# A change to a kernel

A Trainium2 kernel in Tile. Each change is traced through the code before it is run; then its result is given, and at the end why.

## The inputs

From the reference program:

~~~python
D_MODEL = 1024
BATCH = 1
SEQ = 512
DEPTH = 1
HEAD_DIM = 64
FOX_HEADS = 8
NSA_HEADS = 8
NSA_KV_HEADS = 2
CMP_BLOCK = 32
CMP_STRIDE = 16
CMP_HIDDEN = 256
SLC_BLOCK = 64
SLC_TOPK = 16
WINDOW = 512
Q_BLOCK = 128
N_GROUPS = 4
EXPERTS_PER_GROUP = 4
N_EXPERTS = N_GROUPS * EXPERTS_PER_GROUP
TOP_K_IN_GROUP = 2
D_EXPERT = 512
RMS_EPS = 1e-6
NEG_INF = -1e30
FORCE_SCORE = 1e4
FOX_W = FOX_HEADS * HEAD_DIM
NSA_W = NSA_HEADS * HEAD_DIM
NSA_KV_W = NSA_KV_HEADS * HEAD_DIM
IN_COLS = (FOX_W, FOX_W, FOX_W, FOX_HEADS,
           NSA_W, NSA_KV_W, NSA_KV_W, NSA_KV_W, NSA_KV_W, NSA_KV_W, NSA_KV_W, 3 * NSA_HEADS,
           D_MODEL, D_MODEL)
D_IN = sum(IN_COLS)
A_HEADS = 8
A_HEAD_DIM = 64
A_WIDTH = A_HEADS * A_HEAD_DIM
DECAY_LORA = 64
ICLR_LORA = 64
DECAY_SCALE = 0.6065306597
GN_EPS = 64e-5
B_HEADS = 8
QK_NOPE_DIM = 64
QK_ROPE_DIM = 32
V_HEAD_DIM = 64
Q_LORA_RANK = 256
KV_LORA_RANK = 128
B_WIDTH = B_HEADS * V_HEAD_DIM
ROPE_THETA = 10000.0
NORM_EPS = 1e-6
def setup_inputs(seed=0):
    out = dict(first_inputs(seed))
    for name, value in second_inputs(seed + 1).items():
        if name != "x":
            out[name + "_2"] = value
    return out
def setup_inputs(seed=0):
    import zlib
    import numpy as np
    out = dict(_drawn_inputs(seed))
    spreads = {}
    factors = {'fox_q_g': 6.794,
     'fox_k_g': 3.632,
     'nsa_q_g': 7.496,
     'nsa_k_g': 5.155,
     'b_router': 8.0,
     'b_gate_2': 23.002,
     'k_k_2': 47.704,
     'gn_bias_2': 57.281,
     'g_q_2': 8.0,
     'g_kv_2': 6.847,
     'w0_2': 3.307,
     'w_decay_up_2': 5.807,
     'w_iclr_up_2': 2.775,
     'k_a_2': 8.0,
     'gn_gain_2': 8.0}
    for name, (base, spread) in spreads.items():
        noise = np.random.default_rng([zlib.crc32(name.encode()), seed]).standard_normal(out[name].shape)
        drawn = base * np.exp(spread * noise) if base else spread * noise
        out[name] = __import__('jax').numpy.asarray(drawn.astype(out[name].dtype))
    for name, factor in factors.items():
        out[name] = (out[name] * factor).astype(out[name].dtype)
    return out
~~~

## The kernel

This version passes the check below. Parts that the changes do not touch are left out, as marked.

~~~python
import math
from contextlib import ExitStack
import numpy as np
import concourse.bass as bass
import concourse.tile as tile
from concourse import mybir
from concourse._compat import with_exitstack
FT = mybir.dt.float32
FR = mybir.dt.float32r
F16 = mybir.dt.float16
BF = mybir.dt.bfloat16
I32 = mybir.dt.int32
AF = mybir.ActivationFunctionType
OP = mybir.AluOpType
# ... lines 15 to 17 left out
S = 512
# ... lines 19 to 25 left out
LA, LH, CX, GE = (4,6,3,2)
# ... lines 27 to 32 left out
class Ctx:
    def __init__(self, tc, es):
        self.tc, self.nc, self.es = tc, tc.nc, es
        self.cst = es.enter_context(tc.tile_pool(name="cst", bufs=1))
        self.sm = None
        self.turn, self.share = 0, SHARE
        self.cv = {}
        self.ps = es.enter_context(tc.tile_pool(name="ps", bufs=1, space=PSUM))
        self.dram = es.enter_context(tc.tile_pool(name="dr", bufs=1, space=DRAM))
        self.wp = None
    def bank(self, tag, shape, dt=FT):
        bufs = {"mm": 2, "s": 2, "pt": 2, "pv": 1, "x": 1}[tag]
        return self.ps.tile(shape, dt, name=tag, tag=tag, bufs=bufs)
# ... lines 46 to 61 left out
        for _ in range(3):
# ... lines 63 to 69 left out
    def split(self, hi, lo, src, scale=1.0):
        nc = self.nc
        nc.scalar.activation(hi, src, AF.Copy, scale=scale)
# ... lines 73 to 100 left out
        for _, f in loads + products:
# ... lines 102 to 105 left out
        ws, bank = [], {}
# ... lines 107 to 126 left out
    def silu2_to_dram(self, pool, dst, scale=lambda i: 0.5):
# ... lines 128 to 144 left out
    def merge(self, pool, tag, x, w, gd, md, mix, mh, ml):
        nc = self.nc
        late = []
        for c0 in (0, 512):
# ... lines 149 to 153 left out
            def turn(i, k0, m):
                pt = self.bank("pt", [128, 4, 128])
                for k in range(4):
                    nc.tensor.transpose(pt[:, k], m[:, 128 * k:128 * k + 128], self.ident)
                ts = slice(128 * i, 128 * i + 128)
                self.split(mh[:, k0:k0 + 4, ts], ml[:, k0:k0 + 4, ts], pt, 0.5)
# ... lines 160 to 176 left out
        for _, f in loads[:first]:
# ... lines 178 to 197 left out
        for _, f in products[-8:]:
# ... lines 199 to 204 left out
        ps = self.bank("pt", [128, S])
# ... lines 206 to 209 left out
    def constants(self):
# ... lines 211 to 213 left out
        self.ident = cst.tile([128, 128], FT)
        nc.vector.tensor_scalar(self.ident, relf, 0.0, None, op0=OP.is_equal)
# ... lines 216 to 219 left out
    def vectors(self, spec, bank="pt"):
# ... lines 221 to 234 left out
        pt = self.bank(bank, [128, S])
        nc.tensor.transpose(pt[:, :total], rows, self.ident[:total, :total])
        cv = self.cst.tile([128, total], FT, name="cvec")
        nc.vector.tensor_copy(cv, pt[:, :total])
        self.cv |= {k: cv[:, a:b] for k, (a, b) in cols.items()}
class Fill:
# ... lines 241 to 257 left out
    def pull(self, time):
        self.debt += time
        while self.steps and self.debt > 0:
            _, t, f = self.steps.pop(0)
            self.debt -= t
            f()
# ... lines 264 to 267 left out
class Attention:
# ... lines 269 to 274 left out
    def pair(self, two, gcol, name, bufs):
        c, nc = self.c, self.c.nc
        pt = c.bank("x", [128, S])
        for i in range(NT):
            nc.tensor.transpose(pt[:, 128 * i:128 * i + 128], two[:, i].rearrange("p a b -> p (a b)"), c.ident)
        hi = self.pool.tile([128, S], FR, name=name + "h", bufs=bufs)
        lo = self.pool.tile([128, S], FR, name=name + "l", bufs=bufs)
        c.split(hi, lo, pt, gcol)
        return hi, lo
# ... lines 284 to 295 left out
    def values(self, z, nh, pool, name):
        c, nc = self.c, self.c.nc
        mx = c.sm.tile([128, 1], FT, name="vmx")
        nc.vector.tensor_reduce(mx, z, axis=AX.XY, op=OP.max, apply_absolute_value=True)
        ma = c.sm.tile([128, 1], FT, name="vma")
        nc.gpsimd.partition_all_reduce(ma, mx, 128, bass.bass_isa.ReduceOp.max)
        nc.vector.tensor_scalar(ma, ma, 1e-30, None, op0=OP.max)
        sc = c.sm.tile([128, 1], FT, name="vsc")
        nc.vector.reciprocal(sc, ma)
        nc.vector.tensor_scalar(sc, sc, PSC, None, op0=OP.mult)
        back = c.sm.tile([128, 1], FT, name=name + "b", bufs=1)
        nc.vector.tensor_scalar(back, ma, 1.0 / PSC, None, op0=OP.mult)
        vh = pool.tile([128, NT, nh, 65], F16, name=name + "h", bufs=1)
        vl = pool.tile([128, NT, nh, 65], F16, name=name + "l", bufs=1)
        nc.gpsimd.memset(vh[:, :, :, 64:], 1.0)
        nc.gpsimd.memset(vl[:, :, :, 64:], 0.0)
        z = z.rearrange("p i (h d) -> p i h d", d=64)
        nc.scalar.activation(vh[:, :, :, :64], z, AF.Copy, scale=sc)
        nc.vector.scalar_tensor_tensor(vl[:, :, :, :64], z, sc, vh[:, :, :, :64], op0=OP.mult, op1=OP.subtract)
        return vh, vl, back
    def run(self, jobs, fill, rate, hooks=()):
# ... lines 317 to 371 left out
        pt = c.bank("pt", [128, S])
# ... lines 373 to 379 left out
    def _values(self, live, u, n, tiles, jobs):
        c, nc, tc = self.c, self.c.nc, self.c.tc
        _, v, done = jobs[n]
# ... lines 383 to 407 left out
def _head_norm(c, z, w, name, scr_pool):
    nc = c.nc
    nh = w // 64
    ss = c.sm.tile([128, NT, nh], FT, name="hn" + name, bufs=1)
    for i in range(NT):
        sq = scr_pool.tile([128, 512], FT, name="t", bufs=2)
# ... lines 414 to 416 left out
def first_mixer(c, I, at, hh, hl):
    nc, tc = c.nc, c.tc
    w_in = I["w_in"][0]
    A = Attention(c, at)
# ... lines 421 to 446 left out
    pt = c.bank("x", [128, S])
# ... lines 448 to 454 left out
        for _, f in steps[a][1][8 * i + k0:8 * i + k0 + 4]:
            f()
    def turn(i, q):
        pt = c.bank("pt", [128, 4, 128])
        for k in range(4):
            nc.tensor.transpose(pt[:, k], x[i][:, 512 * q + 128 * k:512 * q + 128 * k + 128], c.ident)
        nc.vector.tensor_mul(xgs[i % 2][:, 512 * q:512 * q + 512].rearrange("p (k n) -> p k n", k=4), pt,
                             gain[:, 4 * q:4 * q + 4, None].to_broadcast([128, 4, 128]))
# ... lines 463 to 513 left out
    def values():
        fx["v"] = A.values(z["zv"], 8, at, "vf")
    def norm(name):
        fx[name] = _head_norm(c, z["z" + name], 512, name, at)
    def fox(h):
        def scale():
            if h % 2 == 0:
                hs = slice(64 * h, 64 * h + 128)
# ... lines 522 to 541 left out
    def turn(i):
        if i == 0:
            ot.extend(at.tile([128, 4, S], FR, name="oah", tag=t, bufs=1) for t in ("kv", "b2"))
        c.token_T(z["zq"], ot[0], [ot[1][:, k] for k in range(4)], i)
# ... lines 546 to 579 left out
    fill = Fill(jobs, c.part_bufs)
# ... lines 581 to 585 left out
    pt = c.bank("pt", [128, NT, 32])
# ... lines 587 to 589 left out
    nc.scalar.activation(gt, gt, AF.Exp, scale=-1.0)
# ... lines 591 to 597 left out
    nc.scalar.activation(sp, sp, AF.Exp, scale=-1.0)
# ... lines 599 to 624 left out
def _compress(c, I, A, at, which, kv, cols, fill):
# ... lines 626 to 636 left out
    pt = c.bank("x", [128, S])
    for i in range(NT):
        nc.tensor.transpose(pt[:, 128 * i:128 * i + 128], kv[:, i, cols:cols + 128], c.ident)
    for g in range(2):
        gs = slice(64 * g, 64 * g + 64)
# ... lines 642 to 650 left out
    ps = c.bank("x", [128, 512])
# ... lines 652 to 663 left out
    nc.scalar.activation(hid, hid, AF.Tanh, scale=math.sqrt(2.0 / math.pi))
# ... lines 665 to 667 left out
    pt = c.bank("x", [128, 2, 64])
# ... lines 669 to 671 left out
class Nsa:
# ... lines 673 to 696 left out
    def keys(self, I, A, kv, fill):
        c, nc, at = self.c, self.c.nc, self.at
        pt = _compress(c, I, A, at, "k", kv, 0, fill)
# ... lines 700 to 704 left out
        ps = c.bank("x", [128, 512])
# ... lines 706 to 708 left out
        ss = c.sm.tile([64, 1], FT, name="kcs")
# ... lines 710 to 715 left out
        for g in range(2):
            gs = slice(64 * g, 64 * g + 64)
            c.split(self.kch[gs, 96:128], self.kcl[gs, 96:128], pk[gs, 32 * g:32 * g + 32], c.cv["nsa_k"][gs])
    def values(self, I, A, kv, fill):
        c, nc, at = self.c, self.c.nc, self.at
        hid = c.sm.tile([128, 2, 64], FT, name="hidh")
        nc.vector.tensor_copy(hid, _compress(c, I, A, at, "v", kv, 128, fill))
        w = A.weights(I["cmp_v_w2"][0], 64)
        for g in range(2):
            rh = at.tile([128, 2, 4, 32], FR, name="rh", tag="ph", bufs=2)
            rl = at.tile([128, 2, 4, 32], FR, name="rl", tag="pl", bufs=2)
            c.split(rh, rl, hid[:, :, None, 32 * g:32 * g + 32].to_broadcast([128, 2, 4, 32]))
            fill.pull((3.0, 1.0)[g])
            ps = c.bank("x", [128, 512])
            for k in range(2):
                c.mm3(ps[:, :64], rh[:, k].rearrange("p a b -> p (a b)"), rl[:, k].rearrange("p a b -> p (a b)"),
                      *w[k], k == 0, k == 1)
            for j in range(4):
                js = slice(32 * j, 32 * j + 32)
                c.split(self.vch[js, g, j], self.vcl[js, g, j], ps[js, :64])
    slopes = [2.0 ** -(h + 1.0) for h in range(8)]
    def start(self, A, proj, gt):
# ... lines 738 to 743 left out
        def norm(name, z, c0, w):
            self.r[name] = _head_norm(c, proj[z][:, :, c0:c0 + w], w, name, at)
        def values(b, z, c0):
            v = A.values(proj[z][:, :, c0:c0 + 128], 2, at, "vsw"[b::2])
            g = self.gt[:, :, :, b + 1]
            nc.vector.tensor_scalar(g, g, v[2], None, op0=OP.mult)
            self.v[b] = v[:2]
        return [gates, lambda: norm("n", "nq", 0, 512), lambda: norm("s", "kv", 256, 128), lambda: values(0, "kv", 384),
                lambda: norm("w", "kw", 0, 128), lambda: values(1, "kw", 128)]
    def jobs(self, A, out):
        c, nc, at = self.c, self.c.nc, self.at
        al, self.K, self.Q, two = {}, {}, {}, {}
        def keys(b):
            z = (self.z["kv"][:, :, 256:384], self.z["kw"][:, :, :128])[b]
            return A.scaled(z.rearrange("p i (a d) -> p i a d", a=2), self.r["sw"[b]])
# ... lines 759 to 761 left out
        def job(h, b):
            g, r = h // 4, h % 4
            def scale():
# ... lines 765 to 768 left out
            def turn():
                if r == 0:
                    self.Q[2 * g + b] = A.pair(two["q"], c.cv["nsa_q"], "q", 4)
# ... lines 772 to 789 left out
    def compressed(self, g):
        c, nc, at = self.c, self.c.nc, self.at
        gs = slice(64 * g, 64 * g + 64)
# ... lines 793 to 821 left out
        def turn():
            p = v["st"][:, 1]
            v["p"] = at.tile([128, 2, S], FR, name="pc", tag="vfh", bufs=1)
            pt = c.bank("x", [128, S])
            for i in range(NT):
                nc.tensor.transpose(pt[:, 128 * i:128 * i + 128], p[:, 128 * i:128 * i + 128], c.ident)
            c.split(v["p"][:, 0], v["p"][:, 1], pt)
        def values(i):
            ph, pl = v["p"][:, 0], v["p"][:, 1]
            ts = slice(128 * i, 128 * i + 128)
            pv = c.bank("x", [128, 4, 64])
            c.mm3(pv.rearrange("p a b -> p (a b)"), ph[:, ts], pl[:, ts], self.vch[:, g].rearrange("p a b -> p (a b)"),
                  self.vcl[:, g].rearrange("p a b -> p (a b)"), True, True)
            tmp = at.tile([128, 4, 64], FT, name="tmp", bufs=2)
            nc.vector.tensor_mul(tmp, pv, v["rs"][:, i, :, None].to_broadcast([128, 4, 64]))
            o = self.ob[:, i, 256 * g:256 * g + 256].rearrange("p (a b) -> p a b", b=64)
            nc.gpsimd.tensor_add(o, o, tmp)
# ... lines 839 to 843 left out
        def emit(i, ps, q=q):
# ... lines 845 to 850 left out
        for _, f in loads:
            f()
        for n, (_, f) in enumerate(products):
# ... lines 854 to 858 left out
def route(c, I, mh, ml, x2d, td, xp, keep):
# ... lines 860 to 894 left out
    def norm(a, b):
        nc.vector.tensor_add(ms[:, 0, a:b], ms[:, 0, a:b], ms[:, 1, a:b])
        rs = c.rsqrt(ms[:, 0, a:b], [128, b - a], 1.0 / D, 1e-6, f"rf{a}")
        for i in range(a, b):
            r[i] = rs[:, i - a:i - a + 1]
            t = xp.tile([128, D], FT, name="t", bufs=2)
            if i < 2:
                nc.vector.scalar_tensor_tensor(t, x1[i], r[i], grow, op0=OP.mult, op1=OP.mult)
            else:
                nc.scalar.activation(t[:, :512], x1[i][:, :512], AF.Copy, scale=r[i])
                nc.gpsimd.tensor_mul(t[:, :512], t[:, :512], grow[:, :512])
                nc.scalar.activation(t[:, 512:], xgs[1], AF.Copy, scale=r[i])
            nc.gpsimd.dma_start(td[128 * i:128 * i + 128], t)
    def after(i, q):
# ... lines 909 to 912 left out
        def turn():
            pt = c.bank("pt", [128, 4, 128])
            for k in range(4):
                nc.tensor.transpose(pt[:, k], xg[:, 128 * k:128 * k + 128], c.ident)
            c.split(th, tl, pt)
            nc.scalar.activation(c.bank("x", [128, 512]), x, AF.Square, accum_out=ms[:, q, i:i + 1])
            if q and i:
                norm(i if i > 1 else 0, i + 1)
# ... lines 921 to 958 left out
    pr = c.bank("pv", [128, NT + 1, 16])
# ... lines 960 to 984 left out
    R = keep.tile([128, NT, 16], FT, name="R")
# ... lines 986 to 1001 left out
    def slot_map(ranks, auxs, b):
        P = []
        for i in range(NT):
            p = sm.tile([128, NS], BF, name="P", bufs=8)
# ... lines 1006 to 1027 left out
def experts(c, I, td, x2d, pools, R, aux, cnt, slot_map):
# ... lines 1029 to 1069 left out
        pt = c.bank("pv", [128, 4, NS])
# ... lines 1071 to 1143 left out
    with tc.manual_schedule(engines=EM):
        ahead(2)
        x, hid, h, rest, late = {0: channels(xe[0])}, {}, {}, None, []
        for j, (e, n, k) in enumerate(pieces):
# ... lines 1148 to 1159 left out
            if (n, k) == (0, 1) and e + GE < 16:
                P, rest = slot(e + GE)
# ... lines 1162 to 1182 left out
    def combine(i):
        for q in range(2):
            ps = c.bank("s", [128, 512])
            qs = slice(512 * q, 512 * q + 512)
# ... lines 1187 to 1201 left out
def first_block(c, I, x2d):
# ... lines 1203 to 1205 left out
    c.hp = left.enter_context(tc.tile_pool(name="hp", bufs=1, reuse_waits="tile"))
# ... lines 1207 to 1209 left out
    with tc.manual_schedule(engines={mybir.EngineType.PE}):
# ... lines 1211 to 1217 left out
        with tc.tile_pool(name="xr", bufs=1, side="right", reuse_waits="tile") as xp:
            routed = route(c, I, mh, ml, x2d, td, xp, rw)
    left.close()
    with tc.tile_pool(name="mo", bufs=1, reuse_waits="tile") as mo:
        early = experts(c, I, td, x2d, (mo, rw), *routed)
    return early, right
KAPPA = 0.6065306597
CH = 64
NC = S // CH
# ... lines 1227 to 1229 left out
class Rwkv:
    def __init__(self, c, I, rk, pr, rr):
        self.c, self.I, self.rk, self.pr, self.rr = c, I, rk, pr, rr
# ... lines 1233 to 1238 left out
        self.incl = cst.tile([128, CH], FT, name="incl")
        nc.vector.tensor_scalar(self.incl, rel, 0.0, None, op0=OP.is_ge)
        self.strict = cst.tile([128, CH], FT, name="strict")
        nc.vector.tensor_scalar(self.strict, rel, 0.0, None, op0=OP.is_gt)
        self.ones2 = cst.tile([128, 128], FT, name="ones2")
        nc.vector.memset(self.ones2, 0.0)
        for h in range(2):
            hs = slice(64 * h, 64 * h + 64)
# ... lines 1247 to 1250 left out
    def prepare(self, uh, ul, fill, rate):
        c, nc, I, rk, pr = self.c, self.c.nc, self.I, self.rk, self.pr
# ... lines 1253 to 1258 left out
        nc.vector.tensor_scalar(self.ka2, c.cv["k_a"], 0.5, None, op0=OP.mult)
        f = self.shifted(uh, ul, 12, "f_v")
        fill.pull(rate)
        th = pr.tile([64, S], FT, name="f_r", bufs=1)
        nc.scalar.activation(th, f[:64], AF.Tanh)
        tw = pr.tile([128, S], FR, name="tw", tag="Pm", bufs=1)
        ta = pr.tile([128, S], FR, name="ta", tag="iP", bufs=1)
        nc.scalar.activation(tw[:64], th, AF.Copy)
        nc.vector.tensor_sub(tw[64:], th, tw[:64].bitcast(FT))
        nc.scalar.activation(ta[64:], f[64:], AF.Copy)
        nc.vector.tensor_sub(ta[:64], f[64:], ta[64:].bitcast(FT))
        ups = []
        for name, th_, tl_ in (("w_decay_up_2", "C", "P"), ("w_iclr_up_2", "kr", "f_k")):
# ... lines 1272 to 1274 left out
            wh = pr.tile([128, S], FR, name=name[:4] + "h", tag=th_, bufs=1)
            wl = pr.tile([128, S], FR, name=name[:4] + "l", tag=tl_, bufs=1)
# ... lines 1277 to 1279 left out
        nc.vector.tensor_scalar(half[:, :4], c.cv["w0"], 0.5, None, op0=OP.mult)
        nc.vector.tensor_scalar(half[:, 4:], c.cv["a0"], 0.5, None, op0=OP.mult)
        self.sig = []
        sw = rk.tile([128, 4, S], FT, name="sw")
        for p in range(4):
            ws = slice(128 * p, 128 * p + 128)
            out = []
            for (wh, wl), t, b, nm in ((ups[0], tw, "w0", "sw"), (ups[1], ta, "a0", "av")):
# ... lines 1288 to 1290 left out
                o = sw[:, p] if nm == "sw" else rk.tile([128, S], FT, name=nm, bufs=4)
                nc.scalar.activation(o, ps, AF.Tanh, bias=half[:, 4 * (b == "a0") + p:4 * (b == "a0") + p + 1], scale=0.5)
# ... lines 1293 to 1295 left out
            self.sig.append(out)
    def shifted(self, uh, ul, j, name):
        c, nc = self.c, self.c.nc
        piece = c.weight_piece(self.I["w_in_2"][:, 128 * j:128 * j + 128].rearrange("(k p) n -> p k n", p=128), [8, 128])
        ps = c.bank("mm", [128, 512])
        linear_T(c, uh, ul, piece, 128, ps)
        nc.vector.tensor_mul(ps, ps, self.rr)
        f = self.pr.tile([128, S], FT, name=name, bufs=1)
        nc.scalar.activation(f, ps, AF.Copy, scale=self.mu1[:, j:j + 1])
        nc.vector.scalar_tensor_tensor(f[:, 1:], ps[:, :S - 1], c.cv["mu"][:, j:j + 1], f[:, 1:], op0=OP.mult, op1=OP.add)
        return f
    def alloc(self):
        rk = self.rk
        self.GR = [rk.tile([128, NC, 2, CH], FT, name="GR", bufs=4) for _ in range(4)]
# ... lines 1310 to 1411 stand in the diff
            return rk.tile([128, 32, 32], FT, name=name, bufs=3, tag="s4")
        A = s4("A")
        nc.vector.transpose(A.rearrange("p a b -> p (a b)"), self.Ac.rearrange("p t a b -> p (t a b)"))
        Ti = s4("Ti")
        nc.gpsimd.iota(Ti, pattern=[[1, 32], [-1, 32]], base=0, channel_multiplier=0, allow_small_or_imprecise_dtypes=True)
        nc.vector.tensor_scalar(Ti, Ti, 0.0, None, op0=OP.is_equal)
        for j in range(31):
            n, m = 31 - j, j + 1
            tmp = rk.tile([128, 272], FT, name="itmp", tag="sq", bufs=1)
            t = tmp[:, :n * m].rearrange("p (a b) -> p a b", b=m)
            nc.vector.tensor_mul(t, A[:, j + 1:, j:j + 1].to_broadcast([128, n, m]),
                                 Ti[:, j:j + 1, :m].to_broadcast([128, n, m]))
            nc.vector.tensor_add(Ti[:, j + 1:, :m], Ti[:, j + 1:, :m], t)
            fill.pull(rate)
        Tt = s4("Tt")
# ... lines 1427 to 1466 stand in the diff
        yT = rk.tile([128, 4, S], FT, name="yT", tag="sw", bufs=1)
        yt = c.hp.tile([128, 2, 4, S], FR, name="yt", tag="f16", bufs=2)
        var = {}
        st = None
        def centre(cc):
            y = yT[:, :, CH * cc:CH * cc + CH]
            ps = c.bank("x", [128, 4, CH])
            nc.tensor.matmul(ps, self.ones2, y, start=True, stop=True)
            nc.vector.scalar_tensor_tensor(y, ps, -1.0 / 64, y, op0=OP.mult, op1=OP.add)
            sq = rk.tile([128, 4, CH], FT, name="ysq", tag="sq", bufs=1)
            nc.scalar.activation(sq, y, AF.Square)
            return sq
        def spread(cc, sq):
            ps = c.bank("x", [128, 4, CH])
            nc.tensor.matmul(ps, self.ones2, sq, start=True, stop=True)
            if cc % 4 == 0:
                var[0] = rk.tile([128, 4, S // 2], FT, name="var", tag="s4", bufs=3)
            nc.vector.tensor_scalar(var[0][:, :, CH * (cc % 4):CH * (cc % 4) + CH], ps, 1.0 / 64, 64e-5,
                                    op0=OP.mult, op1=OP.add)
            if cc % 4 == 3:
                self.finish(cc // 4, yT, var[0], zad, yt)
        for cc in range(NC):
            BK = rk.tile([128, 4, 128], FT, name="BKc", tag="BK", bufs=2)
            Gm = rk.tile([128, 4, 2, CH], FT, name="Gmc", tag="Gm", bufs=2)
            nc.sync.dma_start(BK, self.BKd[:, :, cc].rearrange("a p n -> p a n"))
            nc.sync.dma_start(Gm.rearrange("p a h t -> p a (h t)"), self.Gmd[:, :, cc].rearrange("a p n -> p a n"))
            U5 = self.UV[:64, cc].rearrange("p (a h) v -> p a h v", h=2)
            R = rk.tile([128, 4, CH], FT, name="R", bufs=1)
            if cc:
                pr = c.bank("s", [128, 4, CH])
                for p in range(4):
                    for h in range(2):
                        hs = slice(64 * h, 64 * h + 64)
                        nc.tensor.matmul(pr[hs, p], self.GR[p][hs, cc, 0], st[hs, p], start=True, stop=True)
                for h in range(2):
                    hs = slice(64 * h, 64 * h + 64)
                    nc.vector.tensor_add(R[hs], pr[hs], U5[:, :, h])
            else:
                for h in range(2):
                    nc.vector.tensor_copy(R[64 * h:64 * h + 64], U5[:, :, h])
            fill.pull(rate / 3)
            if cc:
                sq = centre(cc - 1)
            pu = c.bank("s", [128, 4, CH])
# ... lines 1511 to 1517 stand in the diff
            if cc + 1 < NC:
                pn = c.bank("pv", [128, 4, CH])
                for p in range(4):
                    for h in range(2):
                        hs = slice(64 * h, 64 * h + 64)
                        nc.tensor.matmul(pn[hs, p], BK[:, p, hs], self.UV[:, cc, 2 * p + h], start=True, stop=True)
                sn = rk.tile([128, 4, CH], FT, name="st", bufs=2)
                if cc:
                    nc.gpsimd.tensor_mul(sn, st, self.PC[:, :, cc:cc + 1].to_broadcast([128, 4, CH]))
                    nc.vector.tensor_add(sn, sn, pn)
                else:
                    nc.vector.tensor_copy(sn, pn)
            fill.pull(rate / 3)
            if cc:
                spread(cc - 1, sq)
            py = c.bank("pt", [128, 4, CH])
            last = None
            for p in range(4):
                for h in range(2):
                    hs = slice(64 * h, 64 * h + 64)
                    uv, gm = self.UV[:, cc, 2 * p + h], Gm[:, p, h]
                    def group():
                        if cc:
                            nc.tensor.matmul(py[hs, p], st[hs, p], self.GR[p][hs, cc, 1], start=True, stop=False)
                        return nc.tensor.matmul(py[hs, p], uv, gm, start=not cc, stop=True)
# ... lines 1543 to 1547 left out
            nc.scalar.activation(yT[:, :, CH * cc:CH * cc + CH], py, AF.Copy)
            if cc + 1 < NC:
                st = sn
        fill.pull(rate / 3)
        sq = centre(NC - 1)
        fill.pull(rate / 3)
        spread(NC - 1, sq)
        return yt
    def finish(self, a, yT, v, zad, yt):
        c, nc, rk = self.c, self.c.nc, self.rk
        ts = slice(256 * a, 256 * a + 256)
        y = yT[:, :, ts]
        z = rk.tile([128, 4, S // 2], FT, name="z", tag="s4", bufs=3)
        nc.sync.dma_start(z, zad[:, :, ts].rearrange("a p n -> p a n"))
        nc.scalar.activation(v, v, AF.Ln)
        nc.scalar.activation(v, v, AF.Exp, scale=-0.5)
        nc.vector.tensor_mul(y, y, v)
        for p in range(4):
            pc = slice(p, p + 1)
            nc.vector.tensor_scalar(y[:, p], y[:, p], c.cv["gn_gain"][:, pc], c.cv["gn_bias"][:, pc],
                                    op0=OP.mult, op1=OP.add)
            nc.gpsimd.tensor_add(y[:, p], y[:, p], self.bv[p][:, ts])
        nc.vector.scalar_tensor_tensor(y, y, 0.5, z, op0=OP.mult, op1=OP.mult)
        c.split(yt[:, 0, :, ts], yt[:, 1, :, ts], y)
def trig(c, I, pool):
# ... lines 1573 to 1605 left out
    def turn():
        pt = c.bank("mm", [128, S])
        for i in range(NT):
            nc.tensor.transpose(pt[:, 128 * i:128 * i + 128], cs[:, i], c.ident)
        qs = -1.0 / math.sqrt(96.0)
        csq = pool.tile([128, S], FT, name="sg", bufs=2)
        nc.gpsimd.memset(csq[:64], qs)
        nc.scalar.activation(csq[64:], pt[64:], AF.Copy, scale=qs)
        c.csqd = c.dram.tile([128, S], FT, name="csqd")
        nc.sync.dma_start(c.csqd, csq)
    return turn
def mla(c, I, ml, zc, zbd, od, fill, rate):
    nc = c.nc
    A = Attention(c, ml)
# ... lines 1620 to 1624 left out
    ss = c.sm.tile([128, 2, NT], FT, name="lss")
    sq = c.bank("s", [128, 512])
# ... lines 1627 to 1633 left out
    kr = ml.tile([128, NT, 128], FT, name="kr", tag="t2", bufs=1)
# ... lines 1635 to 1643 left out
    pt = c.bank("pt", [128, S])
# ... lines 1645 to 1654 left out
        pt = c.bank("pt", [128, S])
# ... lines 1656 to 1678 left out
        ps = c.bank("pt", [128, 512])
# ... lines 1680 to 1686 left out
    def keys(h):
        pk = c.bank("x", [128, 512])
        w2 = [x[:, 0, h:h + 2].rearrange("p h n -> p (h n)") for x in (wkh, wkl)]
        c.mm3(pk, w2[0], w2[1], ckv[:, 0], ckv[:, 1], True, True)
        for a in range(2):
            kh, kl = K[(h + a) % 4]
            c.split(kh[:64], kl[:64], pk[64 * a:64 * a + 64])
# ... lines 1694 to 1723 left out
def second_block(c, I, x2d, early, right, out):
# ... lines 1725 to 1728 left out
    c.hp = left.enter_context(tc.tile_pool(name="hp2", bufs=1, reuse_waits="tile"))
    c.small(left, "sm3")
    c2 = left.enter_context(tc.tile_pool(name="c2", bufs=1, reuse_waits="tile"))
    uh = c.hp.tile([128, 8, S], FR, name="uh", tag="f16", bufs=2)
    ul = c.hp.tile([128, 8, S], FR, name="ul", tag="f16", bufs=2)
    zc = c2.tile([128, NT, 416], FT, name="zc")
    with tc.tile_pool(name="xp2", bufs=1, reuse_waits="tile") as xp, tc.manual_schedule(engines={mybir.EngineType.PE}):
        x, get, grow, scr, ws = early
        c.turned(x, get, lambda: grow, [xp.tile([128, D], FT, name="xg", bufs=2) for _ in range(2)], scr, uh, ul,
                 c.linear_steps(uh, ul, w_in, 2176, 416, lambda i, ps: nc.scalar.activation(zc[:, i], ps, AF.Copy), ws),
                 2)
        for i in range(NT):
            nc.scalar.activation(zc[:, i], zc[:, i], AF.Copy, scale=c.r[:, i:i + 1])
# ... lines 1742 to 1749 left out
    def z_a(p):
        ws, bank = [], {}
# ... lines 1752 to 1754 left out
        def product(k):
            if k == 0:
                bank[0] = c.bank("mm", [128, 512])
            c.mm3(bank[0], *ws[k], uh[:, k], ul[:, k], k == 0, k == 7)
            if k == 7:
                z = zs[:, p]
                nc.scalar.activation(z, bank[0], AF.Copy)
# ... lines 1762 to 1764 left out
    def z_b(c0):
        return c.linear_steps(uh, ul, w_in, 2592 + c0, 256, c.silu2_to_dram(c2, lambda i:
# ... lines 1767 to 1771 left out
    def gate(c0):
        def emit(i, ps):
            sg = c2.tile([128, 512], FT, name="sg", bufs=2)
            nc.vector.scalar_tensor_tensor(sg[:, :256], ps, c.r[:, i:i + 1], brs[c0], op0=OP.mult, op1=OP.add)
            nc.scalar.activation(sg[:, :256], sg[:, :256], AF.Tanh, scale=0.5)
            nc.sync.dma_start(gd[128 * i:128 * i + 128, c0:c0 + 256], sg[:, :256])
        loads, products = c.linear_steps(uh, ul, w_in, 3104 + c0, 256, emit)
        return loads + [(0, lambda: bias(c0))], products
    with tc.tile_pool(name="ml", bufs=1, reuse_waits="tile") as ml, tc.manual_schedule(engines={mybir.EngineType.PE}):
        fill = Fill({f"z{c0}": z_b(c0) for c0 in (0, 256)} | {f"g{c0}": gate(c0) for c0 in range(0, D, 256)}, c.part_bufs)
        mla(c, I, ml, zc, zbd, od, fill, lambda u: 1.06)
    with tc.tile_pool(name="rk", bufs=1, reuse_waits="tile") as rk, ExitStack() as es:
        with tc.tile_pool(name="pr", bufs=1, side="right", reuse_waits="tile") as pr:
# ... lines 1785 to 1792 stand in the diff
        def load(a):
            od2[a] = c2.tile([128, 2, 512], FT, name="od2", tag="zc", bufs=1)
            nc.sync.dma_start(od2[a], od[256 * a:256 * a + 256].rearrange("(i p) n -> p i n", p=128))
        def turn(i):
            if i == 0:
                ot.extend(pr.tile([128, 4, S], FR, name=n) for n in ("oh", "ol"))
            pt = c.bank(("pv", "x")[i % 2], [128, 4, 128])
            for k in range(4):
                nc.tensor.transpose(pt[:, k], od2[i // 2][:, i % 2, 128 * k:128 * k + 128], c.ident)
            js = slice(128 * i, 128 * i + 128)
            c.split(ot[0][:, :, js], ot[1][:, :, js], pt)
        def up(c0):
            m = []
            def gated(i, ps):
# ... lines 1807 to 1810 left out
                nc.scalar.activation(v, v, AF.Tanh, scale=0.5)
# ... lines 1812 to 1815 left out
            loads, products = c.linear_steps(uh, ul, w_in, 4128 + c0, 256, gated)
# ... lines 1817 to 1819 left out
        zs = rk.tile([128, 4, S], FT, name="zs", tag="sw", bufs=1)
        with tc.manual_schedule(engines={mybir.EngineType.PE}):
            load(0)
            jobs = {"z0": z_a(0), "z1": z_a(1), "t0": ([], [(1.0, lambda: turn(0)), (1.0, lambda: turn(1)), (0.0, lambda: load(1))]),
                    "z2": z_a(2), "z3": z_a(3), "t1": ([], [(1.0, lambda: turn(2)), (1.0, lambda: turn(3))])}
# ... lines 1825 to 1827 left out
            W.invert(fill, 1.2)
            fill.until("z3")
            yt = W.chain(fill, 3.4, zad)
            fill.until(None)
    c.share = SHARE
    with tc.tile_pool(name="fin", bufs=1, reuse_waits="tile") as fin:
        mix = [fin.tile([128, 2, D], FT, name="mix", bufs=2) for _ in range(2)]
# ... lines 1835 to 1837 left out
        nc.sync.dma_start(grow, I["g_post_2"][None, :].to_broadcast([128, D]))
        fm = [fin.tile([128, D], FT, name="fm", bufs=4) for _ in range(NT)]
        ss = fin.tile([128, NT, 2], FT, name="fss")
        def emit(i, ps, c0):
            nc.vector.tensor_mul(fm[i][:, c0:c0 + 512], ps, grow[:, c0:c0 + 512])
            scr = fin.tile([128, 512], FT, name="fscr", bufs=2)
            nc.scalar.activation(scr, ps, AF.Square, accum_out=ss[:, i, c0 // 512:c0 // 512 + 1])
# ... lines 1845 to 1883 left out
~~~

## The check

Each version is built for the chip and then run in the instruction-level simulator with its race detector on. The run must end, and the outputs must be finite and agree with the reference within bounds. A version can fail by a data race, a semaphore race, a deadlock, NaN or inf, wrong values, a read of memory that it has not written, or a refusal by the build. The simulator fills memory that was never written with NaN and refuses most reads of bytes that still belong to an earlier tile. Tile gives a tile its slot at its first write; tiles of one tag take their slots in the order in which the code first writes them, while other ready work may be reordered; a deadlock over slots is found when the kernel is built. The race detector takes semaphore waits and drains, with what follows from them, as order. Queue order serves between TensorE's matmuls and transposes, except in the row-tile case below; on another engine it does not order a compute instruction's write after an earlier compute instruction's read, whatever the distance. It also counts as data races, when nothing orders them, two engines on one PSUM bank and 32-partition quadrant, reads included; two matmuls from different row tiles of one tiling mode into one bank and quadrant; and two Pool instructions in which different Q7 cores both read or both write the same 16 partitions, the cores being counted from each operand's start partition. A wait on an engine's compute instruction covers its earlier compute instructions. Most reads of SBUF or PSUM bytes last written under another tensor's name are refused, padding included.

## Change 1, to the kernel above

~~~diff
--- before.py
+++ after.py
@@ -1310,102 +1310,143 @@
         self.BKd = self.c.dram.tile([4, 128, NC, 128], FT, name="BKd")
         self.Gmd = self.c.dram.tile([4, 128, NC, 128], FT, name="Gmd")
         self.UV = rk.tile([128, NC, 8, CH], FT, name="UV")
-        self.bv = []
+        self.bv, self.GL = [], {}
         self.PC = rk.tile([128, 4, NC], FT, name="PC")
-        self.Ac = rk.tile([128, 32, 4, 8], FT, name="s4a", bufs=3, tag="s4")
-        self.A21 = rk.tile([128, 4, 8, 32], FT, name="A21")
-    def pair(self, uh, ul, p, fill, rate):
-        c, nc, rk = self.c, self.c.nc, self.rk
-        sw, av = self.sig[p]
-        pc = slice(p, p + 1)
-        def T(name):
-            return self.pr.tile([128, S], FT, name=name, bufs=1)
-        C = T("C")
+        self.Ac = rk.tile([128, 32, NC, 4], FT, name="s4a", bufs=3, tag="s4")
+        self.A21 = rk.tile([128, NC, 4, 32], FT, name="A21")
+    def pairs(self, uh, ul, fill, rates):
+        self.decay(0)
+        self.keys(uh, ul, 0)
+        fill.pull(rates[0])
+        self.norm(0)
+        self.receptances(uh, ul, 0)
+        self.values(uh, ul, 0)
+        for p in range(4):
+            more = p < 3
+            if more:
+                self.keys(uh, ul, p + 1)
+            else:
+                fill.pull(rates[1])
+            self.bonus(p)
+            self.turn(p)
+            if more:
+                self.decay(p + 1)
+                self.norm(p + 1)
+            else:
+                fill.pull(rates[1])
+            self.blocks(p, 0)
+            if more:
+                self.receptances(uh, ul, p + 1)
+            else:
+                fill.pull(rates[1])
+            self.blocks(p, 1)
+            if more:
+                self.values(uh, ul, p + 1)
+            else:
+                fill.pull(rates[1])
+            self.own(p)
+    v8 = "p (a b) -> p a b"
+    def T(self, name):
+        return self.pr.tile([128, S], FT, name=name, bufs=1)
+    def decay(self, p):
+        c, nc = self.c, self.c.nc
+        sw = self.sig[p][0]
+        C = self.T("C")
         nc.vector.tensor_tensor_scan(C, self.reset.rearrange("p a b -> p (a b)"), sw, 0.0, op0=OP.mult, op1=OP.add)
         nc.gpsimd.tensor_sub(sw, C, sw)
-        P, Pm, iP = T("P"), T("Pm"), T("iP")
-        nc.scalar.activation(P, C, AF.Exp, scale=-KAPPA)
-        nc.scalar.activation(iP, C, AF.Exp, scale=KAPPA)
-        nc.scalar.activation(Pm, sw, AF.Exp, scale=-KAPPA)
-        P8 = P.rearrange("p (a b) -> p a b", b=CH)
-        nc.vector.tensor_copy(self.PC[:, p], P8[:, :, CH - 1])
-        fk = self.shifted(uh, ul, 4 + p, "f_k")
-        kr = T("kr")
-        nc.vector.tensor_scalar(kr, fk, c.cv["k_k"][:, pc], None, op0=OP.mult)
-        sq = rk.tile([128, S], FT, name="sq", bufs=1)
-        nc.scalar.activation(sq, kr, AF.Square)
-        fill.pull(rate[0])
+        self.P, self.Pm, self.iP = self.T("P"), self.T("Pm"), self.T("iP")
+        nc.scalar.activation(self.P, C, AF.Exp, scale=-KAPPA)
+        nc.scalar.activation(self.iP, C, AF.Exp, scale=KAPPA)
+        nc.scalar.activation(self.Pm, sw, AF.Exp, scale=-KAPPA)
+        nc.vector.tensor_copy(self.PC[:, p], self.P.rearrange(self.v8, b=CH)[:, :, CH - 1])
+    def keys(self, uh, ul, p):
+        c, nc, rk = self.c, self.c.nc, self.rk
+        self.fk = self.shifted(uh, ul, 4 + p, "f_k")
+        self.kr = self.T("kr")
+        nc.vector.tensor_scalar(self.kr, self.fk, c.cv["k_k"][:, p:p + 1], None, op0=OP.mult)
+        self.sq = rk.tile([128, S], FT, name="sq", bufs=1)
+        nc.scalar.activation(self.sq, self.kr, AF.Square)
+    def norm(self, p):
+        c, nc, rk = self.c, self.c.nc, self.rk
+        pc, v8, kr, sq, av = slice(p, p + 1), self.v8, self.kr, self.sq, self.sig[p][1]
         ps = c.bank("s", [128, S])
         nc.tensor.matmul(ps, self.ones2, sq, start=True, stop=True)
         nc.vector.tensor_scalar(sq, ps, 1e-24, None, op0=OP.max)
         nc.scalar.activation(sq, sq, AF.Ln, scale=float(2 ** 20))
         nc.scalar.activation(sq, sq, AF.Exp, scale=-0.5)
         nc.vector.scalar_tensor_tensor(kr, kr, 1024.0, sq, op0=OP.mult, op1=OP.mult)
-        GR = self.GR[p]
-        v8 = "p (a b) -> p a b"
-        nc.vector.scalar_tensor_tensor(GR[:, :, 0], kr.rearrange(v8, b=CH), -1.0, Pm.rearrange(v8, b=CH),
+        nc.vector.scalar_tensor_tensor(self.GR[p][:, :, 0], kr.rearrange(v8, b=CH), -1.0, self.Pm.rearrange(v8, b=CH),
                                        op0=OP.mult, op1=OP.mult)
-        GL = rk.tile([128, NC, 2, CH], FT, name="GL", tag="g4", bufs=2)
+        iP8 = self.iP.rearrange(v8, b=CH)
+        GL = self.GL[p] = rk.tile([128, NC, 2, CH], FT, name="GL", tag="g4", bufs=2)
         nc.vector.scalar_tensor_tensor(kr, av, 1.0, kr, op0=OP.add, op1=OP.mult)
-        nc.vector.scalar_tensor_tensor(GL[:, :, 0], kr.rearrange(v8, b=CH), 0.5, iP.rearrange(v8, b=CH),
-                                       op0=OP.mult, op1=OP.mult)
+        nc.vector.scalar_tensor_tensor(GL[:, :, 0], kr.rearrange(v8, b=CH), 0.5, iP8, op0=OP.mult, op1=OP.mult)
         nc.vector.tensor_scalar(av, av, self.ka2[:, pc], self.ka1[:, pc], op0=OP.mult, op1=OP.add)
-        nc.vector.tensor_mul(av, fk, av)
-        nc.vector.tensor_mul(GL[:, :, 1], av.rearrange(v8, b=CH), iP.rearrange(v8, b=CH))
-        H = rk.tile([128, NC, 2, CH], FT, name="H", tag="g4", bufs=2)
-        nc.gpsimd.tensor_mul(H, GL, self.PC[:, p, :, None, None].to_broadcast([128, NC, 2, CH]))
-        fr = self.shifted(uh, ul, p, "f_r")
-        nc.vector.tensor_mul(GR[:, :, 1], fr.rearrange(v8, b=CH), P8)
-        nc.vector.scalar_tensor_tensor(fr, fr, c.cv["r_k"][:, pc], av, op0=OP.mult, op1=OP.mult)
-        fv = self.shifted(uh, ul, 8 + p, "f_v")
-        fill.pull(rate[1])
+        nc.vector.tensor_mul(av, self.fk, av)
+        nc.vector.tensor_mul(GL[:, :, 1], av.rearrange(v8, b=CH), iP8)
+        self.H = rk.tile([128, NC, 2, CH], FT, name="H", tag="g4", bufs=2)
+        nc.gpsimd.tensor_mul(self.H, GL, self.PC[:, p, :, None, None].to_broadcast([128, NC, 2, CH]))
+    def receptances(self, uh, ul, p):
+        c, nc = self.c, self.c.nc
+        self.fr = self.shifted(uh, ul, p, "f_r")
+        nc.vector.tensor_mul(self.GR[p][:, :, 1], self.fr.rearrange(self.v8, b=CH), self.P.rearrange(self.v8, b=CH))
+        nc.vector.scalar_tensor_tensor(self.fr, self.fr, c.cv["r_k"][:, p:p + 1], self.sig[p][1], op0=OP.mult, op1=OP.mult)
+    def values(self, uh, ul, p):
+        self.fv = self.shifted(uh, ul, 8 + p, "f_v")
+    def bonus(self, p):
+        c, nc, rk = self.c, self.c.nc, self.rk
         ps = c.bank("s", [128, S])
-        nc.tensor.matmul(ps, self.ones2, fr, start=True, stop=True)
+        nc.tensor.matmul(ps, self.ones2, self.fr, start=True, stop=True)
         bv = rk.tile([128, S], FT, name="bv", tag="av", bufs=4)
-        nc.vector.tensor_mul(bv, ps, fv)
+        nc.vector.tensor_mul(bv, ps, self.fv)
         self.bv.append(bv)
+    def turn(self, p):
+        c, nc, rk = self.c, self.c.nc, self.rk
         BK = rk.tile([128, NC, 128], FT, name="BK", bufs=2)
         for q in range(2):
-            qs = slice(4 * q, 4 * q + 4)
             pt = c.bank("pt", [128, 4, 128])
             for j in range(4):
                 t0 = CH * (4 * q + j)
-                nc.tensor.transpose(pt[:64, j], fv[:, t0:t0 + CH], c.ident)
-            nc.scalar.activation(self.UV[64:, qs, 2 * p:2 * p + 2].rearrange("p c h v -> p c (h v)"), pt[:64], AF.Copy)
+                nc.tensor.transpose(pt[:64, j], self.fv[:, t0:t0 + CH], c.ident)
+            nc.scalar.activation(self.UV[64:, 4 * q:4 * q + 4, 2 * p:2 * p + 2].rearrange("p c h v -> p c (h v)"),
+                                 pt[:64], AF.Copy)
+        for q in range(2):
             pt = c.bank("pt", [128, 4, 128])
             for j in range(4):
-                nc.tensor.transpose(pt[:, j], H[:, 4 * q + j].rearrange("p a b -> p (a b)"), c.ident)
-            nc.scalar.activation(BK[:, qs], pt, AF.Copy)
+                nc.tensor.transpose(pt[:, j], self.H[:, 4 * q + j].rearrange("p a b -> p (a b)"), c.ident)
+            nc.scalar.activation(BK[:, 4 * q:4 * q + 4], pt, AF.Copy)
         nc.sync.dma_start(self.BKd[p], BK)
-        Bt = rk.tile([128, NC, 2, CH], FT, name="Bt", tag="s4", bufs=3)
-        Gm = rk.tile([128, NC, 2, CH], FT, name="Gm", bufs=2)
-        for q in range(2):
-            qs, a2 = slice(4 * q, 4 * q + 4), slice(2 * q, 2 * q + 2)
-            gs = [c.bank("s", [128, 2, 2, 128]) for _ in range(2)]
-            for i in range(4):
-                cc = 4 * q + i
-                for h in range(2):
-                    hs = slice(64 * h, 64 * h + 64)
-                    nc.tensor.matmul(gs[h][:, i // 2, i % 2], GL[hs, cc].rearrange("p a b -> p (a b)"),
-                                     GR[hs, cc].rearrange("p a b -> p (a b)"), start=True, stop=True)
-            for h, g in enumerate(gs):
-                for j in range(2):
-                    for b in range(2):
-                        o = 64 * j + 32 * b
-                        ss = slice(32 * b, 32 * b + 32)
-                        nc.vector.tensor_mul(self.Ac[o:o + 32, :, a2, 2 * p + h].rearrange("p t a -> p a t"),
-                                             g[ss, :, j, 32 * b:32 * b + 32],
-                                             self.strict[ss, None, 32 * b:32 * b + 32].to_broadcast([32, 2, 32]))
-                    nc.scalar.activation(self.A21[64 * j:64 * j + 32, a2, 2 * p + h], g[:32, :, j, 32:64], AF.Copy)
-                g4 = g.rearrange("p a j t -> p (a j) t")
-                nc.vector.tensor_mul(Gm[:, qs, h], g4[:, :, CH:], self.incl[:, None, :].to_broadcast([128, 4, CH]))
-                nc.vector.tensor_mul(Bt[64:, qs, h], g4[64:, :, :CH], self.strict[64:, None, :].to_broadcast([64, 4, CH]))
-        nc.sync.dma_start(self.Gmd[p], Gm.rearrange("p c h t -> p c (h t)"))
+    def blocks(self, p, q):
+        c, nc, rk = self.c, self.c.nc, self.rk
+        if q == 0:
+            self.Bt = rk.tile([128, NC, 2, CH], FT, name="Bt", tag="s4", bufs=3)
+            self.Gm = rk.tile([128, NC, 2, CH], FT, name="Gm", bufs=2)
+        Bt, Gm, GL, GR = self.Bt, self.Gm, self.GL[p], self.GR[p]
+        qs = slice(4 * q, 4 * q + 4)
+        gs = [c.bank("s", [128, 4, 128]) for _ in range(2)]
+        for i in range(4):
+            for h in range(2):
+                hs = slice(64 * h, 64 * h + 64)
+                nc.tensor.matmul(gs[h][:, i], GL[hs, 4 * q + i].rearrange("p a b -> p (a b)"),
+                                 GR[hs, 4 * q + i].rearrange("p a b -> p (a b)"), start=True, stop=True)
+        for h, g in enumerate(gs):
+            nc.vector.tensor_mul(Bt[64:, qs, h], g[64:, :, :CH], self.strict[64:, None, :].to_broadcast([64, 4, CH]))
+            for b in range(2):
+                o, ss = 64 * h + 32 * b, slice(32 * b, 32 * b + 32)
+                nc.scalar.activation(self.Ac[o:o + 32, :, qs, p].rearrange("p t a -> p a t"), g[ss, :, ss], AF.Copy)
+            nc.scalar.activation(self.A21[64 * h:64 * h + 32, qs, p], g[:32, :, 32:64], AF.Copy)
+            nc.vector.tensor_mul(Gm[:, qs, h], g[:, :, CH:], self.incl[:, None, :].to_broadcast([128, 4, CH]))
+        if q:
+            nc.sync.dma_start(self.Gmd[p], Gm.rearrange("p c h t -> p c (h t)"))
+    def own(self, p):
+        c, nc = self.c, self.c.nc
+        pb = c.bank("s", [128, NC, CH])
+        for cc in range(NC):
+            for h in range(2):
+                nc.tensor.matmul(pb[64 * h:64 * h + 64, cc], self.Bt[64:, cc, h], self.UV[64:, cc, 2 * p + h],
+                                 start=True, stop=True)
         for h in range(2):
-            pb = c.bank("s", [64, NC, CH])
-            for cc in range(NC):
-                nc.tensor.matmul(pb[:, cc], Bt[64:, cc, h], self.UV[64:, cc, 2 * p + h], start=True, stop=True)
-            nc.scalar.activation(self.UV[:64, :, 2 * p + h], pb, AF.Copy)
+            nc.scalar.activation(self.UV[:64, :, 2 * p + h], pb[64 * h:64 * h + 64], AF.Copy)
     def invert(self, fill, rate):
         c, nc, rk = self.c, self.c.nc, self.rk
         def s4(name):
@@ -1427,40 +1468,35 @@
         nc.vector.transpose(Tt.rearrange("p a b -> p (a b)"), Ti.rearrange("p a b -> p (a b)"))
         Tr = s4("Tr")
         nc.vector.transpose(Tr.rearrange("p a b -> p (a b)"), Ti.rearrange("p t s -> p s t"))
-        TT = [rk.tile([128, 2, 2, 4, CH], FT, name="TT", tag="g4", bufs=2) for _ in range(2)]
+        TT = [rk.tile([128, 4, 4, CH], FT, name="TT", tag="g4", bufs=2) for _ in range(2)]
         for a in range(2):
             nc.gpsimd.memset(TT[a], 0.0)
-        Tt5 = Tt.rearrange("p t (a h) -> p a h t", a=4)
-        Tr5 = Tr.rearrange("p s (a h) -> p a h s", a=4)
-        Zs = s4("Zs").rearrange("p (a h) s -> p a h s", a=4)
-        for j in range(2):
-            q0, q1 = slice(64 * j, 64 * j + 32), slice(64 * j + 32, 64 * j + 64)
-            for a in range(0, 4, 2):
-                pz = c.bank("s", [128, 2, 8, 32])
-                for aa in range(2):
-                    for h in range(8):
-                        nc.tensor.matmul(pz[q1, aa, h], self.A21[q0, a + aa, h], Tr5[q0, a + aa, h], start=True, stop=True,
-                                         tile_position=(64 * j, 64 * j + 32))
-                nc.scalar.activation(Zs[q1, a:a + 2], pz[q1], AF.Copy)
+        Tt5 = Tt.rearrange("p t (a r) -> p a r t", a=NC)
+        Tr5 = Tr.rearrange("p s (a r) -> p a r s", a=NC)
+        Zs = s4("Zs").rearrange("p (a r) s -> p a r s", a=NC)
+        for h in range(2):
+            q0, q1 = slice(64 * h, 64 * h + 32), slice(64 * h + 32, 64 * h + 64)
+            for a in range(0, NC, 4):
+                pz = c.bank("s", [128, 4, 4, 32])
+                for aa in range(4):
+                    for p in range(4):
+                        nc.tensor.matmul(pz[q1, aa, p], self.A21[q0, a + aa, p], Tr5[q0, a + aa, p], start=True, stop=True,
+                                         tile_position=(64 * h, 64 * h + 32))
+                nc.scalar.activation(Zs[q1, a:a + 4], pz[q1], AF.Copy)
             fill.pull(rate)
+            for b, qb in ((0, q0), (1, q1)):
+                for a in range(2):
+                    nc.vector.tensor_copy(TT[a][qb, :, :, 32 * b:32 * b + 32], Tt5[qb, 4 * a:4 * a + 4])
+        fill.pull(2 * rate)
+        for a in range(0, NC, 4):
+            pz = c.bank("pt", [128, 4, 4, 32])
             for h in range(2):
-                for b, qb in ((0, q0), (1, q1)):
-                    o = 64 * h + 32 * b
-                    for a in range(2):
-                        nc.vector.tensor_copy(TT[a][o:o + 32, :, j, :, 32 * b:32 * b + 32], Tt5[qb, 2 * a:2 * a + 2, h::2])
-        fill.pull(2 * rate)
-        for a in range(0, 4, 2):
-            for j in range(2):
-                q1 = slice(64 * j + 32, 64 * j + 64)
-                pz = c.bank("pt", [128, 2, 4, 32])
-                for aa in range(2):
-                    for h in range(8):
-                        o = 64 * (h % 2)
-                        nc.tensor.matmul(pz[o:o + 32, aa, h // 2], Zs[q1, a + aa, h], Tt5[q1, a + aa, h], start=True, stop=True,
-                                         tile_position=(64 * j + 32, o))
-                for h in range(2):
-                    o = slice(64 * h, 64 * h + 32)
-                    nc.scalar.activation(TT[a // 2][o, :, j, :, 32:], pz[o], AF.Copy)
+                q0, q1 = slice(64 * h, 64 * h + 32), slice(64 * h + 32, 64 * h + 64)
+                for aa in range(4):
+                    for p in range(4):
+                        nc.tensor.matmul(pz[q0, aa, p], Zs[q1, a + aa, p], Tt5[q1, a + aa, p], start=True, stop=True,
+                                         tile_position=(64 * h + 32, 64 * h))
+                nc.scalar.activation(TT[a // 4][q0, :, :, 32:], pz[q0], AF.Copy)
         self.TT = TT
     def chain(self, fill, rate, zad):
         c, nc, rk = self.c, self.c.nc, self.rk
@@ -1511,7 +1547,7 @@
             for p in range(4):
                 for h in range(2):
                     hs = slice(64 * h, 64 * h + 64)
-                    nc.tensor.matmul(pu[hs, p], self.TT[cc // 4][hs, cc // 2 % 2, cc % 2, p], R[hs, p], start=True, stop=True)
+                    nc.tensor.matmul(pu[hs, p], self.TT[cc // 4][hs, cc % 4, p], R[hs, p], start=True, stop=True)
             nc.vector.tensor_copy(U5[:, :, 0], pu[:64])
             nc.scalar.activation(U5[:, :, 1], pu[64:], AF.Copy)
             fill.pull(rate / 3)
@@ -1785,8 +1821,7 @@
             W = Rwkv(c, I, rk, pr, rr)
             W.prepare(uh, ul, fill, 12.5)
             W.alloc()
-            for p in range(4):
-                W.pair(uh, ul, p, fill, (2.0, 1.4))
+            W.pairs(uh, ul, fill, (2.0, 2.9))
             fill.until(None)
         pr = es.enter_context(tc.tile_pool(name="ob", bufs=1, side="right", reuse_waits="tile"))
         ot, od2 = [], {}
~~~

### Trace

1. The hunks, in diff order.
   - `alloc`: adds the dict `self.GL`. `Ac` becomes [128, 32, NC, 4] and `A21` becomes [128, NC, 4, 32], with bytes unchanged.
   - `pair` is split into `decay`, `keys`, `norm`, `receptances`, `values`, `bonus`, `turn`, `blocks` and `own`, interleaved by `pairs`. Tags touched: `C P Pm iP kr f_k f_r f_v` (one slot each), `sq` (1), `g4` (2), `av` (4), `s4` (3), `Gm` and `BK` (2). Banks touched: `s`, `pt`, `mm`.
   - `blocks`: `Ac` is copied by ScalarE without the strict mask, at partitions 64h+32b.
   - `own`: one bank `pb` [128, NC, CH] holds both heads.
   - `invert`: `TT`, `Tt5`, `Tr5`, `Zs` are re-indexed by (chunk, pair), with the head on the partition half.
   - `chain`: the `TT` index changes. The caller uses `pairs`.

2. One-slot tiles: does a new tile's first write precede a read of the old one? The unrolled order is decay0, keys0, norm0, rec0, val0, keys1, bonus0, turn0, decay1, norm1, blocks(0,0), rec1, blocks(0,1), val1, own0, keys2, bonus1, and so on.
   - `f_k`, `kr`, `sq` of pair 0 are last read in norm0; keys1 comes later.
   - `P` is last read in rec0 (`self.P.rearrange(...)`); decay1 comes later. rec1 reads decay1's `P`, and decay2 follows it.
   - `C` is used only inside decay. `Pm` and `iP` are last read in the norm that follows their decay.
   - `f_r` of pair 0 is last read in bonus0; rec1 comes later. `f_v` of pair 0 is last read in bonus0 and turn0; val1 comes later.
   The last trip, p=3, creates none of these. Each attribute still names the right pair at its use: `self.H` is replaced in norm1 after turn0, and `self.Bt` is used by own0 before blocks(1,0). Each handover is in order.

3. Tag `av`: `bv` shares four slots with the four `av` tiles. bv0 needs av0 released. Its last read is `self.sig[p][1]` in rec0, ahead of bonus0. bv1 needs av1, last read in rec1, ahead of bonus1. The same holds for pairs 2 and 3.

4. Tag `g4`, two slots: can it deadlock? First writes run GL0, H0, GL1, H1, GL2, H2, GL3, H3, TT, TT. GL0 and H0 fill both slots. GL1 in norm1 needs H0 free; its readers are turn0's transposes, already written. H1, also in norm1, needs GL0 free, but GL0 is read by blocks(0,0) and blocks(0,1), written later. So the Pool multiply `self.H` must be delayed past those matmuls.

   Do those matmuls depend on H1? They read GL0 and GR0. The second half needs the two `s` banks, drained by DVE and ScalarE operations that read `strict` and `incl` and write `Bt`, `Gm`, `Ac`, `A21`. None reads H1 or needs a later Pool operation. rec1, in between, does not read H1 either. The first reader of H1 is turn1, after blocks(0,1) in PE order. GL2 needs H1 free (turn1, before norm2), H2 needs GL1 (blocks(1,1), before turn2), and H3 likewise. The TT tiles wait on turn3 and blocks(3,1). decay1's subtraction precedes H1, and decay2 is not needed by blocks(0,·). No cycle.

5. Tag `s4`, three slots: in blocks(0,0) Bt0 is written before Ac, then Bt1 takes the third. Bt2 needs Bt0 free, whose reader is own0, already issued. Bt3 needs own1. In `invert`, A takes a free slot and Ti another after own3, and Ac is released by the first transpose; that sequence is unedited.

6. `blocks` shapes and engines: `gs[h]` is [128, 4, 128] fp32, 2048 bytes, one bank each. Head 0 uses row tile 0 and head 1 row tile 64, in separate banks. For h=1, b=1: `Ac[96:128, :, qs, p]` rearranged is [32, 4, 32], and `g[32:64, :, 32:64]` is [32, 4, 32]. ScalarE reads PSUM and writes fp32 SBUF, which is legal. h and b cover partitions 0, 32, 64 and 96; qs and p cover all 8×4 columns, so the DVE transpose in `invert` reads only written bytes. DVE and ScalarE both read `g`, one tensor in one bank; the Trainium skill's PSUM page says two engines on a bank and quadrant collide, reads included, and Tile orders such pairs within a tensor.

7. Does losing the strict mask on `Ac` change values? `Ac` holds [s, t, x], x = 4·chunk + pair. The block transpose gives A[x, t, s]. The loop reads only `A[:, j + 1:, j:j + 1]`, that is t > s: j=0 reads t 1..31 against s 0, and j=30 reads t 31 against s 30. Diagonal and upper entries are never read. `Bt` keeps its mask and `Gm` keeps `incl`.

8. `own`: `pb` is 8·64·4 = 2048 bytes, one bank. Every matmul has K on partitions 64–127, so there is one row tile; outputs fall on partitions 0–63 or 64–127. All use `start=True`, on distinct columns within each partition half, with nothing accumulated, so cleared bits are harmless. ScalarE moves [64, NC, CH] into `self.UV[:64, :, 2 * p + h]`; the matmuls read `UV[64:]`, written by turn(p).

9. `invert` values. `Tt5[s, c, p, t]` and `Tr5[t, c, p, s]` follow x = 4c+p, matching `Ac`. The first product takes `A21[q0]` with `Tr5[q0]` and gives (A21·T11)[t', s] on q1; `Zs` stores it. The second takes `Zs[q1]` with `Tt5[q1]` and gives (T22·A21·T11) as [s, t] on q0, copied to columns 32 onward of q0. The diagonal copies fill q0 columns 0–31 and q1 columns 32–63; q1 columns 0–31 keep the memset zero. `Zs` is read only on q1, which was written.

10. Row tiles in the second product: h=0 uses row tile 32 into partitions 0–31, h=1 row tile 96 into partitions 64–95, both in one `pt` bank. Is this a collision? The check counts bank and quadrant, and the quadrants here are 0 and 2. In the first product each `pz` has a single row tile. Nothing is shared.

11. `chain`: chunk 5 reads `TT[1][hs, 1, p]`; `TT[1]` was filled from `Tt5[qb, 4:8]`, so index 1 is chunk 5. Chunks 0 and 7 read `TT[0][..,0]` and `TT[1][..,3]`. These agree.

12. `fill.pull` now runs once before norm0 and four times at p=3. The left-out lines decide what those steps are; `fill.until(None)` still drains them. Between pulls `shifted` needs one `mm` bank of two. The printed lines show no cycle.

13. Weighing: no step leaves a fault. The riskiest new access is the write of H(p+1) into the slot of GL(p) while blocks(p,·) still has to read it. It closes because those matmuls precede turn(p+1) on PE and need nothing from H(p+1). Some risk stays in unseen fill steps and slot handling. The forecast is a pass.

Verdict before the run: it passes the check (chance of passing: 85 in 100).

### Result

The version passed the check. It also gave the right result on a Trainium2 chip.

## Why change 1 passed

A near version produced NaN or inf:

~~~text
NonfiniteError: itmp_15021 has 42 nonfinite elements, 0.1708984375%
~~~

From that version to this one:

~~~diff
--- before.py
+++ after.py
@@ -1311,5 +1311,5 @@
         self.Gmd = self.c.dram.tile([4, 128, NC, 128], FT, name="Gmd")
         self.UV = rk.tile([128, NC, 8, CH], FT, name="UV")
-        self.bv = []
+        self.bv, self.GL = [], {}
         self.PC = rk.tile([128, 4, NC], FT, name="PC")
         self.Ac = rk.tile([128, 32, NC, 4], FT, name="s4a", bufs=3, tag="s4")
@@ -1379,5 +1379,5 @@
                                        op0=OP.mult, op1=OP.mult)
         iP8 = self.iP.rearrange(v8, b=CH)
-        GL = self.GL = rk.tile([128, NC, 2, CH], FT, name="GL", tag="g4", bufs=2)
+        GL = self.GL[p] = rk.tile([128, NC, 2, CH], FT, name="GL", tag="g4", bufs=2)
         nc.vector.scalar_tensor_tensor(kr, av, 1.0, kr, op0=OP.add, op1=OP.mult)
         nc.vector.scalar_tensor_tensor(GL[:, :, 0], kr.rearrange(v8, b=CH), 0.5, iP8, op0=OP.mult, op1=OP.mult)
@@ -1422,5 +1422,5 @@
             self.Bt = rk.tile([128, NC, 2, CH], FT, name="Bt", tag="s4", bufs=3)
             self.Gm = rk.tile([128, NC, 2, CH], FT, name="Gm", bufs=2)
-        Bt, Gm, GL, GR = self.Bt, self.Gm, self.GL, self.GR[p]
+        Bt, Gm, GL, GR = self.Bt, self.Gm, self.GL[p], self.GR[p]
         qs = slice(4 * q, 4 * q + 4)
         gs = [c.bank("s", [128, 4, 128]) for _ in range(2)]
~~~

`pairs` runs `self.norm(p + 1)` before `self.blocks(p, 0)` and `self.blocks(p, 1)`. When pair 0's blocks are traced, pair 1's `GL` tile already exists, so the place most easily broken is which tile `blocks` names. `GL = self.GL[p] = ...` and `GL, GR = self.GL[p], self.GR[p]` keep each pair's tile. The rule comes from the code: a Python attribute holds only its last assignment.

In the near version `self.GL` was one attribute. For p = 0, 1, 2 the block products took the next pair's keys, scaled by that pair's `iP`, against this pair's `GR`, which carries `P` and `Pm`. For later rows t > s the two exponents no longer belong to one decay, so the product can be very large. No `strict` mask touches those rows. `invert` then multiplies such entries over 31 steps.

The message names `itmp`. 42 over 0.1708984375% is 24,576 = 128 · 192 elements, so n·m = 24·8, which fits j = 7 or j = 23. Overflow in that recurrence is the likely source.

The surviving `GL` also keeps its slot in tag `g4`. H of pair 1 waits for pair 0's block matmuls, which need nothing from that H; the build closed this without a deadlock.

The trace in hindsight. The forecast was right. Step 4 decided it: it followed GL0 as a tile alive until blocks(0,1) and showed that H1 can wait for it. Step 2 tested attribute replacement for `self.H` and `self.Bt` and concluded "Each attribute still names the right pair at its use", but it never quoted the `self.GL[p]` key, the line the near version lacks. Step 7's count (j = 0 reads t 1..31, j = 30 reads t 31) holds, and it fits a failure that comes from the lower entries rather than the dropped mask. Step 12 rested on the left-out fill steps; the pass settles that doubt for these rates, and step 4's slot doubt.

To carry over. When a per-pair routine is split into stages that interleave pairs, check for each value kept on `self` whether the next pair's stage assigns it before this pair's last stage reads it, and whether the tile's slot can stay held that long.
